# A change to a kernel

A Trainium2 kernel in raw Bass. Each change is traced through the code before it is run; then its result is given, and at the end why.

## The inputs

From the reference program:

~~~python
D_MODEL = 1024
BATCH = 1
SEQ = 512
DEPTH = 1
D_A = 512
HEAD_DIM_A = 128
N_HEADS_A = D_A // HEAD_DIM_A
CHUNK_A = 64
N_HEADS_B = 8
HEAD_DIM_B = 64
D_B = N_HEADS_B * HEAD_DIM_B
IDX_HEADS = 8
IDX_DIM = 64
TOPK_MAX = 256
Q_BLOCK = 128
N_BUCKETS = 32
MAX_DISTANCE = 128
ALPHA = (2 * DEPTH) ** 0.25
BETA = (8 * DEPTH) ** -0.25
LN_EPS = 1e-5
RMS_EPS = 1e-6
SPLITS = [D_A, D_A, D_A, D_A, D_B, D_B, D_B, D_B, IDX_HEADS * IDX_DIM, IDX_DIM, IDX_HEADS, D_MODEL, D_MODEL]
N_IN = sum(SPLITS)
kernel_name = "hgrn2_dsa_gated_hybrid_deepnorm"
_drawn_inputs = setup_inputs
def setup_inputs(seed: int = 0) -> dict:
    key = jax.random.key(seed)
    ks = jax.random.split(key, 12)
    f32 = jnp.float32
    x = jax.random.normal(ks[0], (BATCH, SEQ, D_MODEL), f32)
    w_in = jax.random.normal(ks[1], (DEPTH, D_MODEL, N_IN), f32) * D_MODEL ** -0.5
    b_in = jax.random.normal(ks[2], (DEPTH, N_IN), f32) * 0.02
    w_up_a = jax.random.normal(ks[3], (DEPTH, D_A, D_MODEL), f32) * (D_A ** -0.5) * BETA
    w_up_b = jax.random.normal(ks[4], (DEPTH, D_B, D_MODEL), f32) * (D_B ** -0.5) * BETA
    w_out = jax.random.normal(ks[5], (DEPTH, D_MODEL, D_MODEL), f32) * (D_MODEL ** -0.5) * BETA
    lb_logits = jax.random.normal(ks[6], (DEPTH, D_A), f32) * 0.5
    norm_a_g = 1.0 + 0.02 * jax.random.normal(ks[7], (DEPTH, D_A), f32)
    rel_bias = jax.random.normal(ks[8], (N_BUCKETS, N_HEADS_B), f32) * 0.5
    ln_g = 1.0 + 0.02 * jax.random.normal(ks[9], (DEPTH, D_MODEL), f32)
    ln_b = 0.02 * jax.random.normal(ks[10], (DEPTH, D_MODEL), f32)
    return {"x": x, "w_in": w_in, "b_in": b_in, "w_up_a": w_up_a, "w_up_b": w_up_b, "w_out": w_out,
            "lb_logits": lb_logits, "norm_a_g": norm_a_g, "rel_bias": rel_bias, "ln_g": ln_g, "ln_b": ln_b}
def setup_inputs(seed=0):
    import zlib
    import numpy as np
    out = dict(_drawn_inputs(seed))
    spreads = {}
    factors = {'b_in': 8.0,
     'w_up_b': 2.876,
     'norm_a_g': 8.0,
     'rel_bias': 8.0,
     'ln_g': 2.845,
     'ln_b': 2.92}
    for name, (base, spread) in spreads.items():
        noise = np.random.default_rng([zlib.crc32(name.encode()), seed]).standard_normal(out[name].shape)
        drawn = base * np.exp(spread * noise) if base else spread * noise
        out[name] = __import__('jax').numpy.asarray(drawn.astype(out[name].dtype))
    for name, factor in factors.items():
        out[name] = (out[name] * factor).astype(out[name].dtype)
    return out
~~~

## The kernel

This version passes the check below. Parts that the changes do not touch are left out, as marked.

~~~python
from contextlib import ExitStack
import numpy as np
import concourse.bass as bass
from concourse import mybir
F32 = mybir.dt.float32
F32R = mybir.dt.float32r
I32 = mybir.dt.int32
ALU = mybir.AluOpType
ACT = mybir.ActivationFunctionType
P = 128
D_MODEL, SEQ, DEPTH = 1024, 512, 1
D_A = D_B = 512
HEADS_A, HEADS_B, HEADS_I = 4, 8, 8
TOPK = min(256, SEQ // 4)
BUCKETS, MAX_DISTANCE = 32, 128
ALPHA = (2 * DEPTH) ** 0.25
LN_EPS, RMS_EPS = 1e-5, 1e-6
KT = D_MODEL // P
TB = SEQ // P
UW = 256
QSCALE = 64 ** -0.5
# ... lines 22 to 26 left out
NSEG = SEQ // SEG
# ... lines 28 to 37 stand in the diff
NPROJ = [sum(n != "kiwi" and not n.startswith("up") for n in UNITS[:u]) for u in range(NMAIN + 1)]
DOTS = [(b, h) for b in range(1, TB) for h in range(HEADS_I)]
ITEMS = [(b, 4 * g + h) for g in range(2) for b in range(TB) for h in range(4)]
GROUPS = [(g, b) for g in range(2) for b in range(TB)]
# ... lines 42 to 58 left out
TREE_AT = (1, 2, 2, 4, 4, 7, 7)
# ... lines 60 to 65 stand in the diff
DMA_SCRATCH, CONST_BYTES, ALIGNED = 4096, 128, 6144
# ... lines 67 to 69 left out
    for b, first, per in ((1, 18, 1.7), (2, 28, 1.7), (3, 38, 1.5)):
# ... lines 71 to 73 left out
def hybrid_kernel(nc, x_t, x_tok, w_units, w_kiwi, b_cols, b_ia, b_vb, lb_cols, g_cols, rel_bias,
                  ln_g, ln_b, one_hot, ident, causal, tree_masks, out):
    with ExitStack() as ctx:
        def sb(name, shape, dt=F32, stack=ctx):
            return stack.enter_context(nc.sbuf_tensor(name, shape, dt))
        def sem(name):
            return ctx.enter_context(nc.semaphore(name))
# ... lines 81 to 87 stand in the diff
            with ExitStack() as s:
                sb(f"two_slots_{n}", [P, 2 * KT * UW], stack=s)
                with ExitStack() as s2:
                    x_raw.append(sb(f"x_raw_{n}", [P, KT // 2, SEQ], stack=s2))
# ... lines 92 to 98 stand in the diff
        z_b = sb("z_b", [P, HEADS_B // 2, SEQ])
        U1 = 78 * 1024 + 512
        with ExitStack() as s:
# ... lines 102 to 124 left out
        with ExitStack() as s:
# ... lines 126 to 136 left out
            with ExitStack() as s2:
                dec_1, log_1 = (sb(n, [P, 2, 2 * SEQ], stack=s2) for n in ("dec_1", "log_1"))
            att = sb("att", [P, 2, TB, SEQ], stack=s)
            with ExitStack() as s2:
# ... lines 141 to 154 stand in the diff
        with ExitStack() as s:
# ... lines 156 to 159 left out
        with ExitStack() as s:
            ln_gb = sb("ln_gb", [P, 2, D_MODEL], stack=s)
# ... lines 162 to 173 stand in the diff
        bias_ia, bias_vb = sb("bias_ia", [P, D_A]), sb("bias_vb", [P, D_B])
# ... lines 175 to 177 left out
        eps = sb("eps", [P, 2])
# ... lines 179 to 191 stand in the diff
        first_in = [sem(f"first_in{j}") for j in range(len(FIRST))]
        early_in = sem("early_in")
# ... lines 194 to 200 left out
        ln_in = sem("ln_in")
        res_in = [sem(f"res_in{t}") for t in range(TB)]
# ... lines 203 to 206 left out
        lb_step, lb_exp, lb_log, dve_step = (sem(n) for n in ("lb_step", "lb_exp", "lb_log", "dve_step"))
        x_hi_done, x_lo_done = sem("x_hi_done"), sem("x_lo_done")
        hi_done, lo_done, lo_dve = sem("hi_done"), sem("lo_done"), sem("lo_dve")
        part_done = sem("part_done")
        proj_out = [sem(f"proj_out{j}") for j in range(2)]
# ... lines 212 to 214 left out
        out_out = [sem(f"out_out{j}") for j in range(2)]
        up_out = [sem(f"up_out{j}") for j in range(4)]
# ... lines 217 to 226 left out
        rms_done, branch_a, ones_done = (sem(n) for n in ("rms_done", "branch_a", "ones_done"))
# ... lines 228 to 236 stand in the diff
        def raw(u):
            return kiwi_raw if u == 0 else w_raw[:, u % 2, :].rearrange("p (k n) -> p k n", k=KT)
        def slot(u):
            return SLOTS.get(u, (u + 1) % 2 if 8 < u < 17 else u % 2)
# ... lines 241 to 246 left out
        def gate_tiles(n, count):
            return gate_a[n // 4][:, n % 4:n % 4 + count, :]
# ... lines 249 to 267 stand in the diff
            return 2 * u + i if u else 1
        def wait_lo(eng, u, n):
            if u == 0:
                eng.wait_ge(kiwi_lo_done, n)
            elif u == 1:
                eng.wait_ge(first_lo_done, len(FIRST))
            elif u in LO_DVE:
                eng.wait_ge(lo_dve, 4 * LO_DVE.index(u) + n)
            else:
                eng.wait_ge(lo_done, 4 * (u - 2 - sum(d < u for d in LO_DVE)) + n)
# ... lines 278 to 309 left out
        def queries(b):
            return slice(b * P, b * P + P)
# ... lines 312 to 327 left out
        def later_halves(h):
# ... lines 329 to 334 stand in the diff
            u, i = (q // 4 - 1, 1) if q % 4 == 0 else (q // 4, 0)
            if u < 0 or q % 2 or not UNITS[u][2:].isdigit():
# ... lines 337 to 351 left out
        def _(sp):
# ... lines 353 to 361 left out
            for k in range(KT):
                sp.dma_start(x_tile(k), x_t[:, k, :]).then_inc(x_in[k], 16)
                for j in first_piece(k):
                    c = slice(FIRST[j][0] * UW, FIRST[j][1] * UW)
                    sp.dma_start(w_raw[:, 1, c], w_units[0][:, c]).then_inc(first_in[j], 16)
                if k == 2:
# ... lines 368 to 374 stand in the diff
                    load_half(u, a)
                if u == 3:
                    for dst, src in ((lb[:, 0, :], lb_cols), (g_a[:], g_cols), (causal_sb[:], causal),
                                     (masks_sb[:], tree_masks), (bias_ia[:], b_ia.partition_broadcast(P)),
                                     (bias_vb[:], b_vb.partition_broadcast(P))):
                        sp.dma_start(dst, src).then_inc(consts_in, 16)
                    sp.wait_ge(table_done, 1)
                    sp.dma_start(t5_row, table[:]).then_inc(row_out, 16)
                if u in (10, 14):
                    both_halves((10, 14).index(u))
                if u == 5:
# ... lines 386 to 401 stand in the diff
        def _(pe):
            def split_product(dst, a_hi, a_lo, b_hi, b_lo, first, last):
                nc.tensor.matmul(dst, a_hi, b_hi, start=first, stop=False)
                nc.tensor.matmul(dst, a_hi, b_lo, start=False, stop=False)
                return nc.tensor.matmul(dst, a_lo, b_hi, start=False, stop=last)
# ... lines 407 to 658 left out
            for u, name in list(enumerate(UNITS))[2:]:
                for q in range(4):
# ... lines 661 to 663 left out
                    elif name[:2] in ("vb", "ia"):
                        quarter_joint(u - int(name[2]), 4 * int(name[2]) + q)
# ... lines 666 to 697 stand in the diff
                nc.scalar.activation(split_target(u, kiwi_hi, x_hi, w_hi)[:, k, :], raw(u)[:, k, :],
                                     ACT.Copy).then_inc(done, 1)
# ... lines 700 to 702 left out
            def split_hi(u, a):
                act.wait_ge(w_in[u % 2][a], 16 * (u // 2))
                if a == 0:
                    wait_split_target(act, u)
                round_tiles(u, slice(4 * a, 4 * a + 4), hi_done)
# ... lines 708 to 710 left out
            def leave_bank(u, i):
# ... lines 712 to 745 left out
                elif kind in ("fa", "qa"):
                    dst = (cum if kind == "fa" else q_a)[:, tile, :]
                    if name == "fa0" and i == 0:
                        act.wait_ge(pen_done, TB - 1)
                elif kind == "ga":
                    dst = gate_tiles(tile, 1)[:, 0, :]
                    if tile == 0:
# ... lines 753 to 763 stand in the diff
# ... lines 764 to 767 left out
                nc.scalar.activation(relus[:, i % 2, 0:n], log_bank[i % 2][:, 0:n], ACT.Relu,
                                     scale=QSCALE).then_inc(log_out[i % 2], 1)
# ... lines 770 to 886 left out
            def inverse_rms(h):
                i = len(ITEMS) + h
                act.wait_ge(turn_full, i + 1)
                nc.scalar.activation(square[:, h % 2, :], turn_bank[i % 2][:], ACT.Ln,
                                     bias=eps[:, 0:1]).then_inc(turn_out[i % 2], 1)
                wait_turn_out(act, i)
                nc.scalar.activation(square[:, h % 2, :], square[:, h % 2, :], ACT.Exp,
# ... lines 894 to 900 stand in the diff
# ... lines 901 to 946 left out
            split_hi(2, 1)
            act.dma_start(rel_sb[:], rel_bias).then_inc(table_in, 16)
# ... lines 949 to 956 stand in the diff
                    leave_bank(u - 1, 1)
                elif j == 2 and u >= 1:
# ... lines 959 to 964 left out
# ... lines 965 to 974 stand in the diff
                    nc.scalar.activation(lb[:, 2, :], lb[:, 1, :], ACT.Exp).then_inc(lb_exp, 1)
# ... lines 976 to 984 left out
                if Q_MERGE + 4 <= q < Q_MERGE + 8:
# ... lines 986 to 990 left out
                    nc.scalar.activation(g, g, ACT.Sigmoid).then_inc(gate_a_done, 1)
# ... lines 992 to 1009 stand in the diff
            def link(ins):
                steps[0] += 1
                ins.then_inc(dve_step, 1)
                dve.wait_ge(dve_step, steps[0])
# ... lines 1014 to 1030 left out
            def leave_bank(u, i):
# ... lines 1032 to 1042 left out
                elif kind == "qi":
                    c = 2 * u + i
                    for h in (4 * int(name[2]) + 2 * i, 4 * int(name[2]) + 2 * i + 1):
                        dve.wait_ge(q_hi_done, h + 1)
                        ins = nc.vector.scalar_tensor_tensor(
# ... lines 1048 to 1050 left out
                elif kind in ("qb", "kb"):
# ... lines 1052 to 1055 left out
                    for e in range(2):
# ... lines 1057 to 1060 left out
                        ins = nc.vector.scalar_tensor_tensor(out=lo, in0=proj_bank[i][rows(h), :],
# ... lines 1062 to 1082 left out
            def add_score(i):
# ... lines 1084 to 1092 left out
                else:
                    dve.wait_ge(relu_used, i)
                    ins = nc.vector.scalar_tensor_tensor(out=score[b][:], in0=relus[:, i % 2, 0:n], scalar=w,
# ... lines 1096 to 1269 left out
            def split_lo(u, j):
                wait_hi(dve, u, j)
                k = slice(2 * j, 2 * j + 2)
                done = lo_dve if u else kiwi_lo_done
                nc.vector.tensor_tensor(split_target(u, kiwi_lo, x_lo, w_lo)[:, k, :], raw(u)[:, k, :],
                                        split_target(u, kiwi_hi, x_hi, w_hi)[:, k, :].bitcast(F32),
                                        ALU.subtract).then_inc(done, 1)
# ... lines 1277 to 1291 left out
            def merge(m):
                u = UNITS.index(f"up{m // 2}")
                dve.wait_ge(part_done, parts(u, m % 2))
                dve.wait_ge(gate_a_done, m // 2 + 1)
                wait_proj_out(dve, f"gb{m // 2}", m % 2)
                if m >= 2:
# ... lines 1298 to 1324 stand in the diff
                    leave_bank(u - 1, 1)
# ... lines 1326 to 1385 left out
                for h in range(HEADS_A):
                    if q == Q_TREE[h // 2] + 9:
                        square_lo(h)
                    if q == Q_TREE[h // 2] + 10:
# ... lines 1390 to 1398 stand in the diff
                if k % 2 == 0:
                    split_lo(0, k // 2)
# ... lines 1401 to 1403 left out
            dve.wait_ge(early_in, 32)
            for q in range(4 * NMAIN):
# ... lines 1406 to 1410 left out
                if q == 10:
                    dve.wait_ge(wi_turned, 1)
                    nc.vector.tensor_scalar(table[:], turn_bank[0][0:HEADS_B, P:P + T5W], 1 / QSCALE, None,
                                            ALU.mult).then_inc(table_done, 1)
# ... lines 1415 to 1442 stand in the diff
            nc.gpsimd.memset(eps[:, 0:1], RMS_EPS)
            nc.gpsimd.memset(eps[:, 1:2], LN_EPS).then_inc(pool_set, 1)
            def split_lo(u, j):
                if u == 8 and j == 0:
                    for i in range(2):
                        wait_proj_out(pool, "za1", i)
                wait_hi(pool, u, j)
                k = slice(2 * j, 2 * j + 2)
                nc.gpsimd.tensor_tensor(split_target(u, kiwi_lo, x_lo, w_lo)[:, k, :], raw(u)[:, k, :],
                                        split_target(u, kiwi_hi, x_hi, w_hi)[:, k, :].bitcast(F32),
                                        ALU.subtract).then_inc(lo_done, 1)
# ... lines 1454 to 1484 left out
            def clear_att():
# ... lines 1486 to 1488 left out
                for a in range(2):
# ... lines 1490 to 1496 stand in the diff
                                split_lo(u, piece)
# ... lines 1498 to 1506 left out
                    clear_att()
# ... lines 1508 to 1518 stand in the diff
    large = exact + (np.log(np.maximum(d, 1).astype(np.float32) / np.float32(exact))
# ... lines 1520 to 1529 left out
def kernel(**inputs):
# ... lines 1531 to 1534 left out
    def unit(rows_by_tile):
        return rows_by_tile.reshape(KT, P, -1).transpose(1, 0, 2).reshape(P, -1)
    units, b_cols = [], np.zeros((P, 2 * NMAIN), np.float32)
    for u, name in enumerate(UNITS):
# ... lines 1539 to 1543 left out
        elif kind == "up":
            c = slice(int(name[2]) * UW, int(name[2]) * UW + UW)
            units.append(unit(np.concatenate([a["w_up_a"][0][:, c], a["w_up_b"][0][:, c]], 0)))
        else:
# ... lines 1548 to 1555 stand in the diff
        "b_ia": b_in[COLUMNS["ia"]:COLUMNS["ia"] + D_A], "b_vb": b_in[COLUMNS["vb"]:COLUMNS["vb"] + D_B],
        "lb_cols": a["lb_logits"][0].reshape(HEADS_A, P).T, "g_cols": a["norm_a_g"][0].reshape(HEADS_A, P).T,
# ... lines 1558 to 1570 left out
~~~

## The check

Each version is built for the chip and then run in the instruction-level simulator with its race detector on. The run must end, and the outputs must be finite and agree with the reference within bounds. A version can fail by a data race, a semaphore race, a deadlock, NaN or inf, wrong values, a read of memory that it has not written, or a refusal by the build. The simulator fills memory that was never written with NaN and refuses most reads of bytes that still belong to an earlier tile.

## Change 1, to the kernel above

~~~diff
--- before.py
+++ after.py
@@ -28,10 +28,13 @@
 LEVELS = (64, 32, 16, 8, 4, 2, 1)
 UNITS = ["kiwi", "qi0", "qi1", "zb0", "zb1", "za0", "za1", "qb0", "kb0", "vb0", "vb1", "qb1", "kb1",
          "ia0", "ia1", "fa0", "fa1", "qa0", "qa1", "ga0", "ga1", "ga2", "ga3",
-         "gb0", "gb1", "up0", "gb2", "up1", "gb3", "up2", "up3"]
+         "gb0", "gb1", "gb2", "gb3", "up0", "up1", "up2", "up3"]
 NMAIN = len(UNITS)
-NOUT = 4
-NU = NMAIN + NOUT
+PAIRS = KT // 2
+HALF = SEQ // 2
+OUT_BLOCKS = ("b11", "b12", "b21", "b22")
+OUT_WEIGHTS = ("b11", "b21", "t1", "t2", "b22", "t3", "t4")
+OUT_ORDER = tuple((n, i) for n in range(len(OUT_WEIGHTS)) for i in range(2))
 COLUMNS = {"qa": 0, "fa": 512, "ia": 1024, "za": 1536, "qb": 2048, "kb": 2560, "vb": 3072, "zb": 3584,
            "qi": 4096, "ki": 4608, "wi": 4672, "ga": 4680, "gb": 5704}
 WKI = 64 + HEADS_I
@@ -60,6 +63,11 @@
 DIAG_AT, FAR_AT = 1, 7
 Q_MERGE = Q_TREE[1] + 11
 LO_DVE = tuple(range(Q_PREP[0] // 4 + 1, Q_MERGE // 4 + 2))
+OUT_HI_AT = {110: (0, 0), 111: (0, 1), 118: (1, 0), 119: (1, 1), 121: (2, 0), 122: (2, 1)}
+OUT_LO_AT = {110: ((0, 0),), 111: ((0, 1),), 114: ((0, 2),), 115: ((0, 3),), 118: ((1, 0),), 119: ((1, 1),),
+             120: ((1, 2),), 121: ((1, 3),)}
+T1_AT = 116
+ON_POOL = ((0, 1), (0, 1), (1,), ())
 ROUNDS = TOPK // 8
 FIRST = ((0, 1), (1, 2), (2, 4), (4, 6), (6, 8))
 WARM = 10
@@ -81,7 +89,7 @@
         sb("align", [P, (ALIGNED - DMA_SCRATCH - CONST_BYTES) // 4])
         x_hi, x_lo = (sb(n, [P, KT, SEQ], F32R) for n in ("x_hi", "x_lo"))
         w_raw = sb("w_raw", [P, 2, KT * UW])
-        w_parts, x_raw, gate_a, x_res = [], [], [], []
+        w_parts, x_raw, gate_a, s_hi = [], [], [], []
         for n in ("hi", "lo"):
             with ExitStack() as s:
                 w_parts.append(sb(f"w_{n}", [P, 3, KT, UW], F32R, s))
@@ -92,7 +100,7 @@
                 with ExitStack() as s2:
                     gate_a.append(sb(f"gate_a_{n}", [P, KT // 2, SEQ], stack=s2))
                 with ExitStack() as s2:
-                    x_res.append(sb(f"x_res_{n}", [P, TB // 2, D_MODEL], stack=s2))
+                    s_hi.append(sb(f"s_hi_{n}", [P, 2, 4, HALF], F32R, s2))
             sb(f"over_{n}", [P, 3 * KT * UW])
         w_hi, w_lo = w_parts
         z_a = sb("z_a", [P, HEADS_A, SEQ])
@@ -141,14 +149,22 @@
                 sq_hi, sq_lo = (sb(n, [P, 2, SEQ], F32R, s2) for n in ("sq_hi", "sq_lo"))
             far = sb("far", [P, 4, 2, SEQ // 2], stack=s)
         with ExitStack() as s:
+            with ExitStack() as s2:
+                w_late = sb("w_late", [P, 2, PAIRS, SEQ], F32R, s2)
+                y_sb = sb("y_sb", [P, TB, D_MODEL], stack=s2)
             o_hi, o_lo = (sb(n, [P, 8, SEQ], F32R, s) for n in ("o_hi", "o_lo"))
-            m_hi, m_lo = (sb(n, [P, KT, SEQ], F32R, s) for n in ("m_hi", "m_lo"))
-            g_b = sb("g_b", [P, 4, SEQ], stack=s)
+            even_hi, even_lo = (sb(n, [P, PAIRS, HALF], F32R, s) for n in ("even_hi", "even_lo"))
+            odd_hi, odd_lo = (sb(n, [P, PAIRS, SEQ], F32R, s) for n in ("odd_hi", "odd_lo"))
             with ExitStack() as s2:
-                ax_hi, ax_lo = (sb(n, [P, SEQ], F32R, s2) for n in ("ax_hi", "ax_lo"))
+                u_sum = sb("u_sum", [P, 2, SEQ], stack=s2)
+            s_raw = sb("s_raw", [P, 4, HALF], stack=s)
+            first_sum = sb("first_sum", [P, 2, SEQ], stack=s)
+            with ExitStack() as s2:
+                s_lo_1 = sb("s_lo_1", [P, 2, 4, HALF], F32R, s2)
+            g_b_1 = sb("g_b_1", [P, 4, SEQ], stack=s)
+            with ExitStack() as s2:
+                v_sum = sb("v_sum", [P, 2, SEQ], stack=s2)
             mix = sb("mix", [P, 2, SEQ], stack=s)
-        with ExitStack() as s:
-            y_sb = sb("y_sb", [P, TB, D_MODEL], stack=s)
         sb("over", [P, U1 // 4])
         with ExitStack() as s:
             v_a = sb("v_a", [P, TB, D_A], stack=s)
@@ -162,12 +178,15 @@
         sb("over_2", [P, 2 * D_MODEL])
         with ExitStack() as s:
             k_hl_g1 = sb("k_hl_g1", [P, 4, SEQ], F32R, s)
+        with ExitStack() as s:
+            g_b_0 = sb("g_b_0", [P, 4, SEQ], stack=s)
+        with ExitStack() as s:
+            s_lo_0 = sb("s_lo_0", [P, 2, 4, HALF], F32R, s)
         k_c = sb("k_c", [P, 2, 2 * SEQ])
         id_sb = sb("id_sb", [P, P])
         causal_sb = sb("causal_sb", [P, P])
         ones_sb = sb("ones_sb", [P, P])
         ones_r = sb("ones_r", [P, P], F32R)
-        id_r = sb("id_r", [P, P], F32R)
         masks_sb = sb("masks_sb", [P, (len(LEVELS) - 2) * 16 + 32], I32)
         att_d = sb("att_d", [P, 2, TB, 32])
         bias = sb("bias", [P, 2 * NMAIN])
@@ -179,13 +198,15 @@
         best8 = sb("best8", [P, 8])
         nmax = sb("nmax", [P, 4])
         prob_sum, prob_rcp = sb("prob_sum", [P, 4]), sb("prob_rcp", [P, 4])
-        stats, aggr, rstd = sb("stats", [P, TB, 2, 6]), sb("aggr", [P, TB, 2]), sb("rstd", [P, TB, 2])
+        stats, aggr, rstd = sb("stats", [P, TB, 2, 6]), sb("aggr", [P, TB, 2]), sb("rstd", [P, TB, 4])
         ps = [ctx.enter_context(nc.psum_tensor(f"bank{i}", [P, 512], F32)) for i in range(8)]
         proj_bank, log_bank, turn_bank, out_bank = ps[0:2], ps[2:4], ps[4:6], ps[6:8]
         kiwi_bank = out_bank[0]
         up_bank = log_bank + turn_bank
         diag_bank, far_bank = turn_bank[1], (turn_bank[0], turn_bank[1], out_bank[1])
-        y_bank = [out_bank + proj_bank, log_bank + turn_bank]
+        c11_bank, c12_bank, m6_bank, c21_bank = out_bank, proj_bank, log_bank, turn_bank
+        out_banks = {"b11": c11_bank, "b21": c11_bank, "t1": c12_bank, "t2": m6_bank, "b22": c12_bank,
+                     "t3": c21_bank, "t4": c21_bank}
         t5_row = nc.dram_tensor("t5_row", [HEADS_B, T5W], F32).ap()
         x_in = [sem(f"x_in{k}") for k in range(KT)]
         w_in = [[sem(f"w_in{j}_{a}") for a in range(2)] for j in range(2)]
@@ -228,9 +249,14 @@
         o_hi_done, o_lo_done = sem("o_hi_done"), sem("o_lo_done")
         mix_done, m_hi_done, m_lo_done = (sem(n) for n in ("mix_done", "m_hi_done", "m_lo_done"))
         diag_full, diag_out, far_full, far_copied = (sem(n) for n in ("diag_full", "diag_out", "far_full", "far_copied"))
-        ax_hi_done, ax_lo_done = sem("ax_hi_done"), sem("ax_lo_done")
+        s_raw_done, s_hi_done, s_lo_done = sem("s_raw_done"), sem("s_hi_done"), sem("s_lo_done")
+        out_in = {n: sem(f"out_in_{n}") for n in OUT_BLOCKS}
+        out_sum, out_hi, out_lo, out_lo_dve = (sem(n) for n in ("out_sum", "out_hi", "out_lo", "out_lo_dve"))
+        first_kept, pre_12, pre_21 = sem("first_kept"), sem("pre_12"), sem("pre_21")
         y_full, y_aggr = sem("y_full"), sem("y_aggr")
-        ln_log, ln_rstd, y_done = sem("ln_log"), sem("ln_rstd"), sem("y_done")
+        ln_log, ln_rstd, ln_shift = sem("ln_log"), sem("ln_rstd"), sem("ln_shift")
+        ln_scaled, ln_mult = sem("ln_scaled"), sem("ln_mult")
+        y_done = [sem(f"y_done{t}") for t in range(TB)]
         rounds = topk_rounds()
         def unit_width(u):
             return WKI if u < NMAIN and UNITS[u] == "kiwi" else UW
@@ -249,19 +275,13 @@
         def split_target(u, kiwi, over_x, ring):
             if u == 0:
                 return kiwi
-            if NMAIN <= u < NMAIN + 2:
-                c = (u - NMAIN) * UW
-                return over_x[:, :, c:c + UW]
             return ring[:, slot(u), :, :]
         def wait_split_target(eng, u):
             if u == 8:
                 for i in range(2):
                     wait_proj_out(eng, "zb1", i)
                 return
-            gb3, up2, up3 = (UNITS.index(n) for n in ("gb3", "up2", "up3"))
-            last = {NMAIN: gb3, NMAIN + 1: gb3, NMAIN + 2: up2, NMAIN + 3: up3}.get(u)
-            if last is None:
-                last = max([v for v in range(1, u) if slot(v) == slot(u)], default=0)
+            last = max([v for v in range(1, u) if slot(v) == slot(u)], default=0)
             if last >= 1:
                 eng.wait_ge(part_done, parts(JOINT.get(last, last), 1))
         def parts(u, i):
@@ -329,6 +349,64 @@
             return strided(att_d[:, 0, 0, h:], [[32, 2 * TB], [2 * h, 16 // h], [1, h]])
         def z_part(n):
             return (z_b if n < 4 else z_a)[:, n % 4, :]
+        def g_b(m):
+            return (g_b_0, g_b_1)[m // 4][:, m % 4, :]
+        def s_part(tiles, j):
+            return tiles[j // 2][:, j % 2, :, :]
+        s_lo = [s_lo_0, s_lo_1]
+        def by_pairs(ring_slot):
+            return ring_slot.rearrange("p k n -> p (k n)").rearrange("p (j n) -> p j n", j=PAIRS)
+        def out_weights(n):
+            if n in (0, 5):
+                return x_hi[:, 0:PAIRS, :], x_lo[:, 0:PAIRS, :]
+            if n in (1, 6):
+                return x_hi[:, PAIRS:, :], x_lo[:, PAIRS:, :]
+            if n == 4:
+                return w_late[:, 0, :, :], w_late[:, 1, :, :]
+            u = UNITS.index({2: "up2", 3: "up3"}[n])
+            return by_pairs(w_hi[:, slot(u), :, :]), by_pairs(w_lo[:, slot(u), :, :])
+        def out_raw(name):
+            u2, u3 = UNITS.index("up2"), UNITS.index("up3")
+            ring = {"b21": u2, "t4": u2, "b22": u3}
+            if name in ring:
+                return w_raw[:, ring[name] % 2, :].rearrange("p (j n) -> p j n", j=PAIRS)
+            return z_a[:] if name in ("b11", "t1", "t2") else z_b[:]
+        def wait_out_raw(eng, name):
+            if name in OUT_BLOCKS:
+                eng.wait_ge(out_in[name], 16)
+            else:
+                eng.wait_ge(out_sum, ("t1", "t2", "t3", "t4").index(name) + 1)
+        LO_ORDER = (0, 1, 4, 3, 5, 6)
+        def wait_out_lo(eng, n, pieces):
+            if n == 2:
+                eng.wait_ge(out_lo_dve, 1)
+            else:
+                eng.wait_ge(out_lo, 4 * LO_ORDER.index(n) + pieces)
+        HI_ORDER = (0, 1, 2, 4, 3, 5, 6)
+        def wait_out_hi(eng, n, half):
+            eng.wait_ge(out_hi, 2 * HI_ORDER.index(n) + half + 1)
+        def wait_y_full(eng, name, i):
+            eng.wait_ge(y_full, OUT_ORDER.index((OUT_WEIGHTS.index(name), i)) + 1)
+        def m_part(m):
+            tiles = (odd_hi, odd_lo) if m % 2 else (even_hi, even_lo)
+            return [t[:, m // 2, :] for t in tiles]
+        def m_columns(m):
+            return slice(0, SEQ if m % 2 else HALF)
+        def row_source(t, half):
+            if half == 1 and t < 2:
+                return c12_bank[t][:]
+            if half == 0 and t >= 2:
+                return c21_bank[t - 2][:]
+            return y_sb[:, t, half * 512:half * 512 + 512]
+        def out_stationary(name, j, i):
+            c = slice(i * P, i * P + P)
+            if name in ("b11", "b21", "t4"):
+                odd = {"b11": 0, "b21": 1, "t4": 1}[name]
+                c = slice(HALF + i * P, HALF + i * P + P) if name == "t4" else c
+                hi, lo = m_part(2 * j + odd)
+                return hi[:, c], lo[:, c]
+            k = {"t1": 0, "t2": 1, "t3": 2, "b22": 3}[name]
+            return s_part(s_hi, j)[:, k, c], s_part(s_lo, j)[:, k, c]
         def wait_dist(eng, p, lv):
             eng.wait_ge(dist_done, 6 * p + lv)
         def part_out_at(q):
@@ -368,7 +446,10 @@
                     sp.dma_start(flat(kiwi_raw[:, KT // 2:KT, :]), w_kiwi[:, KT // 2 * WKI:]).then_inc(kiwi_in[1], 16)
             sp.dma_start(bias[:], b_cols).then_inc(early_in, 16)
             sp.dma_start(id_sb[:], ident).then_inc(early_in, 16)
-            for u in range(2, NU):
+            def load_out(name):
+                sp.dma_start(out_raw(name), w_units[NMAIN - 1 + OUT_BLOCKS.index(name)]
+                             .rearrange("p (j n) -> p j n", j=PAIRS)).then_inc(out_in[name], 16)
+            for u in range(2, NMAIN):
                 if u >= 3:
                     wait_lo(sp, u - 2, 4)
                 for a in range(2):
@@ -386,16 +467,24 @@
                     sp.wait_ge(row_out, 16)
                     slid = bass.AP(t5_row.tensor, t5_row.offset, [[1, P], [T5W, HEADS_B], [1, 2 * P]])
                     sp.dma_start(t5_turned[:], slid).then_inc(t5_in, 16)
+                if UNITS[u] == "up1":
+                    sp.wait_ge(o_lo_done, 4)
+                    load_out("b11")
+                    load_out("b12")
             sp.wait_ge(recur_done, HEADS_A)
             sp.dma_start(ln_gb[:, 0, :], ln_g.partition_broadcast(P)).then_inc(ln_in, 16)
             sp.dma_start(ln_gb[:, 1, :], ln_b.partition_broadcast(P)).then_inc(ln_in, 16)
-            sp.wait_ge(mix_done, KT)
+            wait_lo(sp, UNITS.index("up2"), 4)
+            load_out("b21")
+            wait_lo(sp, UNITS.index("up3"), 4)
+            load_out("b22")
+            sp.wait_ge(part_done, parts(UNITS.index("up3"), 1))
             for t in range(TB):
-                sp.dma_start(x_res[t // 2][:, t % 2, :], x_tok[t]).then_inc(res_in[t], 16)
+                sp.dma_start(y_sb[:, t, :], x_tok[t]).then_inc(res_in[t], 16)
             for t in range(TB):
                 for half in range(2):
                     c = slice(half * 512, half * 512 + 512)
-                    sp.wait_ge(y_done, 2 * t + half + 1)
+                    sp.wait_ge(y_done[t], half + 1)
                     sp.dma_start(out[t][:, c], y_sb[:, t, c]).then_inc(y_out, 16)
             sp.wait_ge(y_out, 16 * 2 * TB)
         @block.tensor
@@ -666,32 +755,36 @@
                     else:
                         quarter_f(u, i, j)
                     side(4 * u + q)
-            for half in range(2):
-                wait_lo(pe, NMAIN + 2 * half + 1, 4)
-                for t in range(TB):
-                    bank = y_bank[half][t]
-                    if half == 0 and t < 2:
-                        pe.wait_ge(out_out[t], len(GROUPS) // 2 + 2)
-                    elif half == 0:
-                        pe.wait_ge(proj_out[t - 2], NPROJ[NMAIN])
-                    else:
-                        pe.wait_ge(up_out[t], 2 * KT // 4)
-                    last_bank = (half, t) == (1, TB - 1)
-                    if last_bank:
-                        pe.wait_ge(ax_lo_done, 1)
-                        nc.tensor.matmul(bank[:], id_r[:], ax_hi[:], start=True, stop=False)
-                        nc.tensor.matmul(bank[:], id_r[:], ax_lo[:], start=False, stop=False)
-                    for k in range(KT):
-                        if half == 0 and t == 0:
-                            pe.wait_ge(m_lo_done, k + 1)
-                        m = m_hi[:, k, queries(t)], m_lo[:, k, queries(t)]
-                        if half == 0:
-                            mm = split_product(bank[:], *m, x_hi[:, k, :], x_lo[:, k, :], k == 0, k == KT - 1)
-                        else:
-                            mm = split_product(bank[:].rearrange("p (s n) -> p s n", s=2), *m,
-                                               w_hi[:, 0:2, k, :], w_lo[:, 0:2, k, :],
-                                               k == 0 and not last_bank, k == KT - 1)
-                    mm.then_inc(y_full, 1)
+            for n, i in OUT_ORDER:
+                name = OUT_WEIGHTS[n]
+                bank, (b_hi, b_lo) = out_banks[name][i], out_weights(n)
+                first = name in ("b11", "t1", "t2", "t3")
+                if name == "b11":
+                    pe.wait_ge(out_out[i], len(GROUPS) // 2 + 2)
+                elif name == "b21":
+                    pe.wait_ge(first_kept, i + 1)
+                elif name == "t1":
+                    pe.wait_ge(proj_out[i], NPROJ[NMAIN])
+                elif name in ("t2", "t3"):
+                    pe.wait_ge(up_out[i + 2 * (name == "t3")], 2 * KT // 4)
+                elif name == "b22":
+                    pe.wait_ge(pre_12, i + 1)
+                else:
+                    pe.wait_ge(pre_21, i + 1)
+                for j in range(PAIRS):
+                    if i == 0:
+                        if name in ("b11", "b21"):
+                            pe.wait_ge(m_lo_done, 2 * j + 1 + (name == "b21"))
+                        elif name == "t1":
+                            pe.wait_ge(s_lo_done, j + 1)
+                        wait_out_lo(pe, n, j + 1)
+                    a_hi, a_lo = out_stationary(name, j, i)
+                    nc.tensor.matmul(bank[:], a_hi, b_hi[:, j, :], start=first and j == 0, stop=False,
+                                     skip_group_check=True)
+                    nc.tensor.matmul(bank[:], a_hi, b_lo[:, j, :], start=False, stop=False, skip_group_check=True)
+                    mm = nc.tensor.matmul(bank[:], a_lo, b_hi[:, j, :], start=False, stop=j == PAIRS - 1,
+                                          skip_group_check=True)
+                mm.then_inc(y_full, 1)
         @block.scalar
         def _(act):
             def round_tiles(u, k, done):
@@ -753,11 +846,9 @@
                         wait_proj_out(act, "za1", 0)
                         wait_proj_out(act, "za1", 1)
                 else:
-                    dst, func = g_b[:, tile % 4, :], ACT.Sigmoid
+                    dst, func = g_b(tile), ACT.Sigmoid
                     if tile == 0:
                         act.wait_ge(branch_a, HEADS_A)
-                    elif tile >= 4:
-                        act.wait_ge(mix_done, tile - 3)
                 nc.scalar.activation(dst, proj_bank[i][:], func, bias=b_col).then_inc(proj_out[i], 1)
             def relu(i):
                 b, h = DOTS[i]
@@ -894,7 +985,43 @@
                                      scale=-0.5).then_inc(rms_done, 1)
             def round_merged(m):
                 act.wait_ge(mix_done, m + 1)
-                nc.scalar.activation(m_hi[:, m, :], mix[:, m % 2, :], ACT.Copy).then_inc(m_hi_done, 1)
+                nc.scalar.activation(m_part(m)[0], mix[:, m % 2, m_columns(m)], ACT.Copy).then_inc(m_hi_done, 1)
+            def round_sums(j):
+                act.wait_ge(s_raw_done, 4 * (j + 1))
+                nc.scalar.activation(s_part(s_hi, j), s_raw[:], ACT.Copy).then_inc(s_hi_done, 1)
+            def split_out_hi(n, half):
+                name = OUT_WEIGHTS[n]
+                if half == 0:
+                    wait_out_raw(act, name)
+                    if n in (0, 1):
+                        act.wait_ge(part_done, parts(UNITS.index("gb3"), 1))
+                    elif n == 2:
+                        act.wait_ge(part_done, parts(UNITS.index("up2"), 1))
+                    elif n in (3, 4):
+                        act.wait_ge(part_done, parts(UNITS.index("up3"), 1))
+                    else:
+                        wait_y_full(act, {5: "b11", 6: "b21"}[n], 1)
+                k = slice(2 * half, 2 * half + 2)
+                nc.scalar.activation(out_weights(n)[0][:, k, :], out_raw(name)[:, k, :], ACT.Copy).then_inc(out_hi, 1)
+            def keep_first(i):
+                wait_y_full(act, "b11", i)
+                nc.scalar.activation(first_sum[:, i, :], c11_bank[i][:], ACT.Copy).then_inc(first_kept, 1)
+            def root(t):
+                act.wait_ge(y_aggr, t + 1)
+                nc.scalar.activation(rstd[:, t, 0:1], aggr[:, t, 1:2], ACT.Ln, bias=eps[:, 1:2]).then_inc(ln_log, 1)
+                act.wait_ge(ln_log, t + 1)
+                nc.scalar.activation(rstd[:, t, 1:2], rstd[:, t, 0:1], ACT.Exp, scale=-0.5).then_inc(ln_rstd, 1)
+            def shift(t):
+                nc.scalar.activation(rstd[:, t, 2:3], aggr[:, t, 0:1], ACT.Copy, scale=-1.0).then_inc(ln_shift, 1)
+                act.wait_ge(ln_rstd, t + 1)
+                act.wait_ge(ln_shift, 2 * t + 1)
+                nc.scalar.activation(rstd[:, t, 3:4], rstd[:, t, 2:3], ACT.Copy,
+                                     scale=rstd[:, t, 1:2]).then_inc(ln_shift, 1)
+                act.wait_ge(ln_shift, 2 * t + 2)
+            def scale_rows(t, half):
+                c = slice(half * 512, half * 512 + 512)
+                nc.scalar.activation(y_sb[:, t, c], row_source(t, half), ACT.Identity, bias=rstd[:, t, 3:4],
+                                     scale=rstd[:, t, 1:2]).then_inc(ln_scaled, 1)
             def side(q):
                 for i in range(2 * (q - Q_DOTS), 2 * (q - Q_DOTS) + 2):
                     if 0 <= i < len(DOTS):
@@ -949,8 +1076,6 @@
             act.dma_start(hot_sb[:], one_hot).then_inc(table_in, 16)
             act.wait_ge(pool_set, 1)
             nc.scalar.activation(ones_r[:], ones_sb[:], ACT.Copy).then_inc(ones_done, 1)
-            act.wait_ge(early_in, 32)
-            nc.scalar.activation(id_r[:], id_sb[:], ACT.Copy).then_inc(ones_done, 1)
             for q in range(4 * NMAIN):
                 u, j = q // 4, q % 4
                 if j == 0 and u >= 1:
@@ -965,10 +1090,8 @@
                 for v in range(3, NMAIN):
                     if q - hi_quarter(v) in (0, 1):
                         split_hi(v, q - hi_quarter(v))
-                if u == NMAIN - 1 and j < 2:
-                    split_hi(NMAIN + 1, j)
-                elif u >= NMAIN - 2 and j >= 2:
-                    split_hi(u + 2 + (u == NMAIN - 1), j - 2)
+                if q in OUT_HI_AT:
+                    split_out_hi(*OUT_HI_AT[q])
                 if q == Q_ITEM[0] - 2:
                     nc.scalar.preload_act_table_set("natural_log_exp_and_others")
                     act.wait_ge(lb_step, 1)
@@ -992,18 +1115,24 @@
                 m = merged_at(q)
                 if m is not None:
                     round_merged(m)
+                    if m % 2:
+                        round_sums(m // 2)
             round_merged(KT - 1)
+            round_sums(PAIRS - 1)
             nc.scalar.preload_act_table_set("natural_log_exp_and_others")
-            split_hi(NMAIN + 3, 0)
-            split_hi(NMAIN + 3, 1)
-            act.wait_ge(m_lo_done, KT)
-            act.wait_ge(res_in[TB - 1], 16)
-            nc.scalar.activation(ax_hi[:], x_res[1][:, 1, 512:], ACT.Copy, scale=ALPHA).then_inc(ax_hi_done, 1)
+            for half in range(2):
+                split_out_hi(4, half)
+            for i in range(2):
+                keep_first(i)
+            for n in (3, 5, 6):
+                for half in range(2):
+                    split_out_hi(n, half)
             for t in range(TB):
-                act.wait_ge(y_aggr, t + 1)
-                nc.scalar.activation(rstd[:, t, 0:1], aggr[:, t, 1:2], ACT.Ln, bias=eps[:, 1:2]).then_inc(ln_log, 1)
-                act.wait_ge(ln_log, t + 1)
-                nc.scalar.activation(rstd[:, t, 1:2], rstd[:, t, 0:1], ACT.Exp, scale=-0.5).then_inc(ln_rstd, 1)
+                root(t)
+                if t < TB - 1:
+                    shift(t)
+                for half in ON_POOL[t]:
+                    scale_rows(t, half)
         @block.vector
         def _(dve):
             steps = [0]
@@ -1298,27 +1427,98 @@
                     dve.wait_ge(m_hi_done, m - 1)
                     dve.wait_ge(m_lo_done, m - 1)
                 fa, fb = 2 * m % 4, (2 * m + 1) % 4
-                mx, gb = mix[:, m % 2, :], g_b[:, m % 4, :]
+                mx, gb = mix[:, m % 2, :], g_b(m)
                 nc.vector.tensor_tensor(mx, up_bank[fa][:], gate_tiles(m, 1)[:, 0, :], ALU.mult).then_inc(up_out[fa], 1)
                 nc.vector.tensor_tensor(gb, up_bank[fb][:], gb, ALU.mult).then_inc(up_out[fb], 1)
                 dve.wait_ge(up_out[fa], m // 2 + 1)
                 dve.wait_ge(up_out[fb], m // 2 + 1)
                 nc.vector.tensor_tensor(mx, mx, gb, ALU.add).then_inc(mix_done, 1)
                 dve.wait_ge(m_hi_done, m + 1)
-                nc.vector.tensor_tensor(m_lo[:, m, :], mx, m_hi[:, m, :].bitcast(F32),
+                hi, lo = m_part(m)
+                nc.vector.tensor_tensor(lo, mix[:, m % 2, m_columns(m)], hi.bitcast(F32),
                                         ALU.subtract).then_inc(m_lo_done, 1)
-            def last_residual_lo():
-                dve.wait_ge(ax_hi_done, 1)
-                nc.vector.scalar_tensor_tensor(out=ax_lo[:], in0=x_res[1][:, 1, 512:], scalar=ALPHA,
-                                               in1=ax_hi[:].bitcast(F32), op0=ALU.mult,
-                                               op1=ALU.subtract).then_inc(ax_lo_done, 1)
-            def residual(t, half):
+            def sum_rows(j):
+                if j:
+                    dve.wait_ge(s_hi_done, j)
+                    dve.wait_ge(s_lo_done, j)
+                even, odd = mix[:, 0, :], mix[:, 1, :]
+                n = 4 * j
+                nc.vector.tensor_tensor(s_raw[:, 0, :], even[:, HALF:], odd[:, HALF:], ALU.add).then_inc(s_raw_done, 1)
+                nc.vector.tensor_tensor(s_raw[:, 2, :], even[:, 0:HALF], even[:, HALF:],
+                                        ALU.subtract).then_inc(s_raw_done, 1)
+                dve.wait_ge(s_raw_done, n + 1)
+                nc.vector.tensor_tensor(s_raw[:, 1, :], s_raw[:, 0, :], even[:, 0:HALF],
+                                        ALU.subtract).then_inc(s_raw_done, 1)
+                dve.wait_ge(s_raw_done, n + 3)
+                nc.vector.tensor_tensor(s_raw[:, 3, :], odd[:, 0:HALF], s_raw[:, 1, :],
+                                        ALU.subtract).then_inc(s_raw_done, 1)
+            def sum_rows_lo(j):
+                dve.wait_ge(s_hi_done, j + 1)
+                nc.vector.tensor_tensor(s_part(s_lo, j), s_raw[:], s_part(s_hi, j).bitcast(F32),
+                                        ALU.subtract).then_inc(s_lo_done, 1)
+            def sum_out(name):
+                dst = out_raw(name)
+                if name == "t1":
+                    wait_out_raw(dve, "b11")
+                    wait_out_raw(dve, "b12")
+                    wait_out_lo(dve, 0, 4)
+                    a, b = out_raw("b12"), out_raw("b11")
+                elif name == "t2":
+                    wait_out_raw(dve, "b22")
+                    dve.wait_ge(out_lo_dve, 1)
+                    a, b = out_raw("b22"), out_raw("t1")
+                elif name == "t3":
+                    a, b = out_raw("b22"), out_raw("b12")
+                else:
+                    wait_out_lo(dve, 1, 4)
+                    dve.wait_ge(out_sum, 2)
+                    a, b = out_raw("t2"), out_raw("b21")
+                nc.vector.tensor_tensor(dst, a, b, ALU.subtract).then_inc(out_sum, 1)
+            def first_sum_lo():
+                wait_out_hi(dve, 2, 1)
+                hi, lo = out_weights(2)
+                nc.vector.tensor_tensor(lo, out_raw("t1"), hi.bitcast(F32), ALU.subtract).then_inc(out_lo_dve, 1)
+            def row_stats(t, half):
+                link(nc.vector.bn_stats(stats[:, t, half, :], row_source(t, half)))
+            def aggregate(t):
+                nc.vector.bn_aggr(aggr[:, t, :], stats[:, t, :, :].rearrange("p a b -> p (a b)")).then_inc(y_aggr, 1)
+            def with_residual(t, half, other):
                 c = slice(half * 512, half * 512 + 512)
-                dve.wait_ge(y_full, TB * half + t + 1)
-                dve.wait_ge(res_in[t], 16)
-                link(nc.vector.scalar_tensor_tensor(out=y_sb[:, t, c], in0=x_res[t // 2][:, t % 2, c], scalar=ALPHA,
-                                                    in1=y_bank[half][t][:], op0=ALU.mult, op1=ALU.add))
-                link(nc.vector.bn_stats(stats[:, t, half, :], y_sb[:, t, c]))
+                link(nc.vector.scalar_tensor_tensor(out=y_sb[:, t, c], in0=y_sb[:, t, c], scalar=ALPHA, in1=other,
+                                                    op0=ALU.mult, op1=ALU.add))
+            def rows_11(i):
+                wait_y_full(dve, "b21", i)
+                dve.wait_ge(res_in[i], 16)
+                with_residual(i, 0, c11_bank[i][:])
+                row_stats(i, 0)
+            def rows_12(i):
+                wait_y_full(dve, "t2", i)
+                dve.wait_ge(first_kept, i + 1)
+                link(nc.vector.tensor_tensor(u_sum[:, i, :], m6_bank[i][:], first_sum[:, i, :], ALU.add))
+                link(nc.vector.tensor_tensor(v_sum[:, i, :], c12_bank[i][:], u_sum[:, i, :], ALU.add))
+                nc.vector.scalar_tensor_tensor(out=c12_bank[i][:], in0=y_sb[:, i, 512:], scalar=ALPHA,
+                                               in1=v_sum[:, i, :], op0=ALU.mult, op1=ALU.add).then_inc(pre_12, 1)
+            def late_residuals(i):
+                dve.wait_ge(res_in[2 + i], 16)
+                with_residual(2 + i, 0, u_sum[:, i, :])
+                with_residual(2 + i, 1, v_sum[:, i, :])
+            def rows_22(i):
+                t = 2 + i
+                wait_y_full(dve, "t3", i)
+                nc.vector.tensor_tensor(y_sb[:, t, 512:], c21_bank[i][:], y_sb[:, t, 512:], ALU.add).then_inc(dve_step, 1)
+                nc.vector.tensor_tensor(c21_bank[i][:], c21_bank[i][:], y_sb[:, t, 0:512], ALU.add).then_inc(pre_21, 1)
+                steps[0] += 1
+                dve.wait_ge(dve_step, steps[0])
+                row_stats(t, 1)
+            def normalise_half(t, half):
+                c = slice(half * 512, half * 512 + 512)
+                y = y_sb[:, t, c]
+                dve.wait_ge(y_aggr, t + 1)
+                link(nc.vector.scalar_tensor_tensor(out=y, in0=row_source(t, half), scalar=aggr[:, t, 0:1],
+                                                    in1=ln_gb[:, 0, c], op0=ALU.subtract, op1=ALU.mult))
+                dve.wait_ge(ln_rstd, t + 1)
+                nc.vector.scalar_tensor_tensor(out=y, in0=y, scalar=rstd[:, t, 1:2], in1=ln_gb[:, 1, c],
+                                               op0=ALU.mult, op1=ALU.add).then_inc(y_done[t], 1)
             def side(q):
                 u, j = q // 4, q % 4
                 if j == 0 and u >= 1:
@@ -1390,9 +1590,17 @@
                         gate_branch_a(h)
                 if Q_MERGE <= q < Q_MERGE + 4:
                     split_branches(q - Q_MERGE)
+                if q == T1_AT:
+                    sum_out("t1")
                 m = merged_at(q)
                 if m is not None:
                     merge(m)
+                    if m % 2:
+                        sum_rows(m // 2)
+                    elif m:
+                        sum_rows_lo(m // 2 - 1)
+                if q == T1_AT + 6:
+                    first_sum_lo()
             for k in range(KT):
                 if k % 4 == 0:
                     round_kiwi(k // 4)
@@ -1415,28 +1623,31 @@
                 if q in (Q_ITEM[0] - 12, Q_ITEM[0] - 10):
                     turn_t5(0 if q == Q_ITEM[0] - 12 else 4)
             merge(KT - 1)
-            for t in range(TB):
-                residual(t, 0)
-                if t == 1:
-                    last_residual_lo()
-            for t in range(TB):
-                if t < TB - 1:
-                    residual(t, 1)
-                else:
-                    dve.wait_ge(y_full, 2 * TB)
-                    link(nc.vector.bn_stats(stats[:, t, 1, :], y_bank[1][t][:]))
-                if t == 0:
-                    dve.wait_ge(ln_in, 32)
-                nc.vector.bn_aggr(aggr[:, t, :], stats[:, t, :, :].rearrange("p a b -> p (a b)")).then_inc(y_aggr, 1)
-                dve.wait_ge(y_aggr, t + 1)
-                for c in (slice(0, 512), slice(512, 1024)):
-                    y = y_sb[:, t, c]
-                    src = y_bank[1][t][:] if t == TB - 1 and c.start else y
-                    link(nc.vector.scalar_tensor_tensor(out=y, in0=src, scalar=aggr[:, t, 0:1], in1=ln_gb[:, 0, c],
-                                                        op0=ALU.subtract, op1=ALU.mult))
-                    dve.wait_ge(ln_rstd, t + 1)
-                    nc.vector.scalar_tensor_tensor(out=y, in0=y, scalar=rstd[:, t, 1:2], in1=ln_gb[:, 1, c],
-                                                   op0=ALU.mult, op1=ALU.add).then_inc(y_done, 1)
+            sum_rows(PAIRS - 1)
+            sum_out("t2")
+            sum_rows_lo(PAIRS - 1)
+            sum_out("t3")
+            dve.wait_ge(ln_in, 32)
+            rows_11(0)
+            sum_out("t4")
+            rows_11(1)
+            rows_12(0)
+            rows_12(1)
+            late_residuals(0)
+            late_residuals(1)
+            for t in range(2):
+                wait_y_full(dve, "b22", t)
+                row_stats(t, 1)
+                aggregate(t)
+            rows_22(0)
+            rows_22(1)
+            for t in (2, 3):
+                wait_y_full(dve, "t4", t - 2)
+                row_stats(t, 0)
+                aggregate(t)
+                for half in range(2):
+                    if half not in ON_POOL[t]:
+                        normalise_half(t, half)
         @block.gpsimd
         def _(pool):
             nc.gpsimd.memset(ones_sb[:], 1.0 / P)
@@ -1490,7 +1701,7 @@
                     ins = nc.gpsimd.memset(att_blocks(a), 0.0)
                 ins.then_inc(att_zero, 1)
             def side(q):
-                for u in range(2, NMAIN + 1):
+                for u in range(2, NMAIN):
                     if u not in LO_DVE:
                         for piece in range(4):
                             if q == hi_quarter(u) + (0, 1, 1, 2)[piece]:
@@ -1508,11 +1719,30 @@
                 for p in range(2):
                     if q == Q_NEAR[p]:
                         far_factors(p)
+            def split_out_lo(n, piece):
+                name = OUT_WEIGHTS[n]
+                wait_out_hi(pool, n, piece // 2)
+                hi, lo = (w[:, piece, :] for w in out_weights(n))
+                nc.gpsimd.tensor_tensor(lo, out_raw(name)[:, piece, :], hi.bitcast(F32), ALU.subtract).then_inc(out_lo, 1)
+            def scale_columns(t, half, done):
+                c = slice(half * 512, half * 512 + 512)
+                pool.wait_ge(ln_scaled, done)
+                nc.gpsimd.tensor_tensor(y_sb[:, t, c], y_sb[:, t, c], ln_gb[:, 0, c], ALU.mult).then_inc(ln_mult, 1)
+                pool.wait_ge(ln_mult, done)
+                nc.gpsimd.tensor_tensor(y_sb[:, t, c], y_sb[:, t, c], ln_gb[:, 1, c], ALU.add).then_inc(y_done[t], 1)
             for q in range(4 * NMAIN):
                 side(q)
-            for u in range(NMAIN + 1, NU):
-                for j in range(4):
-                    split_lo(u, j)
+                for n, piece in OUT_LO_AT.get(q, ()):
+                    split_out_lo(n, piece)
+            for n in LO_ORDER[2:]:
+                for piece in range(4):
+                    split_out_lo(n, piece)
+            pool.wait_ge(ln_in, 32)
+            done = 0
+            for t in range(TB):
+                for half in ON_POOL[t]:
+                    done += 1
+                    scale_columns(t, half, done)
 def t5_one_hot():
     d = np.arange(T5W) - (P - 1)
     exact = BUCKETS // 2
@@ -1548,8 +1778,9 @@
             c = COLUMNS[kind] + int(name[2]) * UW
             units.append(unit(w_in[:, c:c + UW]))
             b_cols[:, 2 * u], b_cols[:, 2 * u + 1] = b_in[c:c + P], b_in[c + P:c + UW]
-    for n in (0, 1, 3, 2):
-        units.append(unit(a["w_out"][0][:, n * UW:n * UW + UW]))
+    by_pair = a["w_out"][0].reshape(PAIRS, 2, P, 2, SEQ)
+    for name in OUT_BLOCKS:
+        units.append(by_pair[:, int(name[1]) - 1, :, int(name[2]) - 1, :].transpose(1, 0, 2).reshape(P, -1))
     arrays = {
         "x_t": x.reshape(SEQ, KT, P).transpose(2, 1, 0), "x_tok": x.reshape(TB, P, D_MODEL),
         "w_units": np.stack(units), "w_kiwi": w_kiwi, "b_cols": b_cols,
~~~

### Trace

1. The diff, in order.
- Constants: `UNITS` puts gb0..gb3 before up0..up3 (indices 23-26, 27-30, `NMAIN` 31). The four trailing w_out units become `OUT_WEIGHTS`, seven products of 256-row halves.
- SBUF: `x_res`, `m_hi/lo`, `ax_*` and `id_r` go. `s_hi`, `w_late`, `even_*`, `odd_*`, `u_sum`, `v_sum`, `s_raw`, `first_sum`, `s_lo_0/1` and `g_b_0/1` arrive, several sharing bytes.
- PSUM: pairs `c11_bank`, `c12_bank`, `m6_bank`, `c21_bank`.
- Semaphores: `s_raw_done`, `out_in`, `out_sum`, `out_hi`, `out_lo`, `first_kept`, `pre_12`, `pre_21`, the `ln_*` set and a `y_done` per tile.
- SP: `load_out`, with residuals loaded into `y_sb`.
- PE: seven products over `PAIRS`.
- ACT: `round_sums`, `split_out_hi`, `keep_first`, `root`, `shift`, `scale_rows`.
- DVE: `sum_rows`, `sum_out`, `rows_*`, `normalise_half`.
- Pool: `split_out_lo`, `scale_columns`.
- Host: w_out cut into four blocks by k-tile parity and column half.

2. Shared bytes. `g_b_0`, `s_lo_0` and `k_c` start at one place, 8192 bytes each. Can `s_lo_0` overwrite a gate that is still needed? `sum_rows_lo(m // 2 - 1)` runs after `merge(m)` for m = 2, writing 4*256*4 = 4096 bytes, which are gates 0 and 1, already used by merges 0 and 1 on the same engine. At m = 4 piece 1 covers gates 2 and 3. `s_lo_1` over `g_b_1` does the same at m = 6 and after merge 7. Each gate product is waited for through `up_out`. Closed. Whether `k_c` and `k_hl_g1` are finished when gb0 writes rests partly on left-out lines; `act.wait_ge(branch_a, HEADS_A)` is the printed guard.

3. `u_sum` shares `s_raw`, 4096 bytes each, and `v_sum` shares `mix`. `rows_12` waits for the t2 product, which the PE issues after `wait_ge(s_lo_done, j + 1)` up to 4, so `s_hi` and `s_lo` have been formed from `s_raw`. `mix` was last read by ACT for m = 7, counted in `m_hi_done`, and by DVE itself. Closed.

4. `sum_rows`. For j = 0 the counts are 1 and 2 for slices 0 and 2, 3 for slice 1 and 4 for slice 3. Slice 1 waits for 1, slice 3 waits for 3, and ACT waits for 4. For j = 3 the base is 12 and ACT waits for 16. With A11 = even first half, A21 = even second half, A12 and A22 likewise from odd: S1 = A21+A22, S3 = A11-A21, S2 = S1-A11, S4 = A12-S2.

5. Buffers of the weights. b11 goes to `z_a` and b12 to `z_b` after `o_lo_done` 4. `sum_out("t1")` writes `z_a` after `wait_out_lo(dve, 0, 4)`, so both parts of b11 exist. t2 writes `z_a` after `out_lo_dve` 1, which follows both ACT halves of t1. t4 overwrites the b21 slot after `wait_out_lo(dve, 1, 4)` and `out_sum` 2. b21 and b22 reach `w_raw` after `wait_lo` of up2 and up3. `split_out_hi(5)` reuses `x_hi` after the b11 product, and n = 6 after the b21 product. No early overwrite appears.

6. PSUM. Is a DVE value in `c12_bank` accumulated upon? t1 starts with `start=first and j == 0`, which sets the bits over the whole bank. DVE then writes the seed, `pre_12` lets the PE go, and b22 uses `start=False`. The Trainium skill's PSUM page states that VectorE writes leave the bits alone and that a matmul without the clear adds where they are set. The same holds for `c21_bank` between t3 and t4. Each seed takes at most one PSUM tensor input: in `rows_22` the second input is `y_sb`. `keep_first` reads `c11_bank` before b21, ordered by `first_kept`. Closed.

7. Order of waits around the tail. PE order is b11, b21, t1, t2, b22, t3, t4 by the tuple `("b11", "b21", "t1", "t2", "b22", "t3", "t4")`. Pool order is n = 0, 1, 4, 3, 5, 6 and ACT's is 0, 1, 2, 4, 3, 5, 6. ACT's n = 3 needs t2 from `sum_out`, which needs b22 loaded, which needs up3's low part; no return edge to ACT is seen. `rows_11` needs b21, whose `first_kept` comes from ACT before n = 3. No cycle.

8. Output semaphores. SP waits `y_done[t]` for half + 1. Tiles 0 and 1 are finished by Pool alone and tile 3 by DVE alone. In tile 2, `ON_POOL[2]` is (1,), so DVE adds one for half 0 and Pool adds one for half 1. Can the wait for 1 be met by Pool's half 1? No printed line orders the two. DVE has two instructions after `y_aggr`, while Pool's half needs the ACT chain `root`, `shift`, `scale_rows` and then two Pool operations, so the expected order is DVE first. This is a possible fault that depends on the schedule.

9. Algebra of the seven products. `sum_out` uses `ALU.subtract` on a, b, the same in0 - in1 sense as raw minus hi in the splits. So T1 = B12-B11, T2 = B22-T1 and T3 = B22-B12. For t4, `a, b = out_raw("t2"), out_raw("b21")` gives T4 = T2-B21.
The products by `out_stationary` are P1 = A11 B11, P2 = A12 B21, P5 = S1 T1, P6 = S2 T2, P3 = S4 B22, P7 = S3 T3, P4 = A22 T4.

10. Are the four results right? C11 = P1+P2 holds. U2 = P1+P6, `v_sum` = U2+P5, and C12 = `v_sum`+P3 holds. C22 = P7+`v_sum` holds.
For C21, `late_residuals` puts ALPHA*x + U2 in `y_sb[:, t, 0:512]`, `rows_22` adds P7 in `c21_bank`, and the PE adds P4.
Expanding U2+P7 = A11 B11 + (A21+A22-A11)(B22-B12+B11) + (A11-A21)(B22-B12) leaves A21 B11 + A22 T2. The wanted value is A21 B11 + A22 B21, which is U2+P7 minus A22(T2-B21).

11. Is a minus hidden elsewhere? `out_stationary("t4")` takes `m_part(2 * j + 1)` with columns from HALF, positive copies. `split_out_hi(6)` is a plain Copy and `split_out_lo` subtracts hi from raw. The host cut is unsigned. `matmul` only accumulates. So rows 256-511, columns 0-511 become A21 B11 + 2 A22 T2 - A22 B21: an error of 2 A22 (T2 - B21), of the size of the data itself.

12. Weighing. The sign of T4 makes finite, wrong outputs on every schedule, in a quarter of the matrix, and the layer norm then spreads the error to all columns of those rows. Tile 2's shared `y_done` is a possible race only if Pool gets ahead. The forecast is wrong values, with the semaphore race as the next candidate.

Verdict before the run: it gives wrong values (chance of passing: 4 in 100).

### Result

The version failed with a semaphore race.

~~~text
SemaphoreRace: Pool (I-5507) increments semaphore 239:y_done2 from 1 to 2 and is not ordered after SP (I-208)'s wait for it >= 1, which can be met by DVE (I-5143) (incremented it to 1) and also by this update: on hardware the wait may pass after either.
~~~

## Trying a fix

Step 8 found it: SP's `y_done[2]` wait for 1 means DVE's half 0, but Pool's unordered increment for half 1 can also meet it. Pool must follow DVE's increment. Steps 9 to 11 show a second slip, the sign of T4, mended by exchanging operands.

~~~diff
--- before.py
+++ after.py
@@ -1473,5 +1473,5 @@
                     wait_out_lo(dve, 1, 4)
                     dve.wait_ge(out_sum, 2)
-                    a, b = out_raw("t2"), out_raw("b21")
+                    a, b = out_raw("b21"), out_raw("t2")
                 nc.vector.tensor_tensor(dst, a, b, ALU.subtract).then_inc(out_sum, 1)
             def first_sum_lo():
@@ -1730,4 +1730,6 @@
                 nc.gpsimd.tensor_tensor(y_sb[:, t, c], y_sb[:, t, c], ln_gb[:, 0, c], ALU.mult).then_inc(ln_mult, 1)
                 pool.wait_ge(ln_mult, done)
+                if ON_POOL[t] == (1,):
+                    pool.wait_ge(y_done[t], 1)
                 nc.gpsimd.tensor_tensor(y_sb[:, t, c], y_sb[:, t, c], ln_gb[:, 1, c], ALU.add).then_inc(y_done[t], 1)
             for q in range(4 * NMAIN):
~~~

Pool's increment now follows the DVE increment that SP's first wait counts, so only half 0 can meet it. DVE's half 0 waits for nothing from Pool's row scaling, so no cycle arises, and no semaphore is added. With T4 = B21-T2 the lower left block comes to A21 B11 + A22 B21. The in-place subtract keeps equal element positions. Rounding of the seven products, or a fault hidden behind the race, remains the main risk. Chance of passing: 88 in 100.

The patched version passed the check.

The pass confirms that the run ends, with no race reported and outputs within the bounds; the patched version was not run on a chip. The wait cures the race. It also holds back Pool's last add of tile 2, which may no longer overlap DVE's half 0. Neither hunk was run alone, so the need for the sign change rests on the arithmetic.

## Why change 1 failed

The message prints the rule: an increment that is not ordered after a wait, and that could itself meet that wait, is a semaphore race. It is also safe when it follows the increments that the wait counted. Before the change DVE made every increment of `y_done`, in tile order, which kept each count tied to one half.

The second fault follows another rule: the matmuls only accumulate, so a term that a matmul is to take away from what its bank holds needs its sign in an operand. The block wants U2 + P7 - A22 (T2 - B21), hence T4 = B21 - T2.

By the code a chip could be harmed by the race: with Pool first, SP would send half 0 of tile 2 before DVE had finished it (not run). The Trainium skill's overview page says that the engines synchronize only through semaphores.

The trace in hindsight. Step 12 went wrong. Step 8 had the fault in hand: "No printed line orders the two." It then called it "a possible fault that depends on the schedule", and step 12 put it below the sign error as a race "only if Pool gets ahead". That assumed that the detector needs the bad order to happen. A missing order is what it reports, here on a run where DVE did come first, and the result came as a race and not as wrong values. The two `.then_inc(y_done[t], 1)` lines and the entry `(1,)` showed this.

Steps 9 to 11 recount correctly, and the patched version takes T4 with the opposite sign. The wrong values of the failing version were never shown by a run.

Step 2 names too weak a closing line: `up_out` covers the products, but the add also reads `gb`. `mix_done` through ACT's `m_hi_done`, awaited in `merge`, closes it. After merge 7 the wait in `sum_rows_lo` for `s_hi_done` does so too, since ACT rounds the sums after `round_merged(KT - 1)`.

To carry over. When a change splits the work that feeds one counting semaphore between two engines, check that each wait below the total can be met only by the intended increment. A likely finishing order does not close the question, and the race detector can object without the bad order happening.
